# A change to a kernel

A Trainium2 kernel in Tile. Each change is traced through the code before it is run; then its result is given, and at the end why.

## The inputs

From the reference program:

~~~python
D_MODEL = 1024
BATCH = 1
SEQ = 1024
DEPTH = 2
DEC_BATCH = 1
DEC_SEQ = 32
PAST_LEN = 256
CHUNK = 64
Q_BLOCK = 128
PLE_DIM = 256
D_FF = 4 * D_MODEL
MLA_HEADS = 8
MLA_NOPE = 64
MLA_ROPE = 32
MLA_V = 64
MLA_Q_LORA = 384
MLA_KV_LORA = 256
MLA_SCALE = (MLA_NOPE + MLA_ROPE) ** -0.5
RET_HEADS = 8
RET_DK = 32
RET_DV = 64
D_MIX = MLA_HEADS * MLA_V + RET_HEADS * RET_DV
ROPE_THETA = 10000.0
EPS = 1e-6
NEG = -1e30
IN_SPLITS = (MLA_Q_LORA, MLA_KV_LORA, MLA_ROPE, RET_HEADS * RET_DK, RET_HEADS * RET_DK,
             RET_HEADS * RET_DV, RET_HEADS * RET_DV)
D_IN = sum(IN_SPLITS)
kernel_name = "hybrid_mla_retention_streaming_step"
_drawn_inputs = setup_inputs
def setup_inputs(seed: int = 0) -> dict:
    key = jax.random.key(seed)
    ks = jax.random.split(key, 24)
    f32 = jnp.float32
    def nrm(k, shape, scale=1.0):
        return jax.random.normal(k, shape, f32) * scale
    def gain(k, shape):
        return 1.0 + 0.05 * jax.random.normal(k, shape, f32)
    return {
        'x_prompt': nrm(ks[0], (BATCH, SEQ, D_MODEL)),
        'x_sample': nrm(ks[1], (DEC_BATCH, DEC_SEQ, D_MODEL)),
        'cache_ckv': nrm(ks[2], (DEPTH, DEC_BATCH, PAST_LEN, MLA_KV_LORA)),
        'cache_krope': nrm(ks[3], (DEPTH, DEC_BATCH, PAST_LEN, MLA_ROPE)),
        'state_ret': nrm(ks[4], (DEPTH, DEC_BATCH, RET_HEADS, RET_DK, RET_DV)),
        'p_prompt': nrm(ks[5], (DEPTH, BATCH, SEQ, PLE_DIM)),
        'p_sample': nrm(ks[6], (DEPTH, DEC_BATCH, DEC_SEQ, PLE_DIM)),
        'norm_mix_w': gain(ks[7], (DEPTH, D_MODEL)),
        'w_in': nrm(ks[8], (DEPTH, D_MODEL, D_IN), D_MODEL ** -0.5),
        'q_norm_w': gain(ks[9], (DEPTH, MLA_Q_LORA)),
        'w_uq': nrm(ks[10], (DEPTH, MLA_Q_LORA, MLA_HEADS * (MLA_NOPE + MLA_ROPE)), MLA_Q_LORA ** -0.5),
        'kv_norm_w': gain(ks[11], (DEPTH, MLA_KV_LORA)),
        'w_ukv': nrm(ks[12], (DEPTH, MLA_KV_LORA, MLA_HEADS * (MLA_NOPE + MLA_V)), MLA_KV_LORA ** -0.5),
        'ret_gn_w': gain(ks[13], (DEPTH, RET_HEADS * RET_DV)),
        'w_out': nrm(ks[14], (DEPTH, D_MIX, D_MODEL), D_MIX ** -0.5),
        'norm_ffn_w': gain(ks[15], (DEPTH, D_MODEL)),
        'w_ff1': nrm(ks[16], (DEPTH, D_MODEL, D_FF), D_MODEL ** -0.5),
        'w_ff2': nrm(ks[17], (DEPTH, D_FF, D_MODEL), D_FF ** -0.5),
        'norm_ple_w': gain(ks[18], (DEPTH, D_MODEL)),
        'w_ple_gate': nrm(ks[19], (DEPTH, D_MODEL, D_MODEL), D_MODEL ** -0.5),
        'w_ple_proj': nrm(ks[20], (DEPTH, PLE_DIM, D_MODEL), PLE_DIM ** -0.5),
        'final_norm_w': gain(ks[21], (D_MODEL,)),
    }
def setup_inputs(seed=0):
    import zlib
    import numpy as np
    out = dict(_drawn_inputs(seed))
    spreads = {}
    factors = {'q_norm_w': 8.0, 'norm_ple_w': 7.07}
    for name, (base, spread) in spreads.items():
        noise = np.random.default_rng([zlib.crc32(name.encode()), seed]).standard_normal(out[name].shape)
        drawn = base * np.exp(spread * noise) if base else spread * noise
        out[name] = __import__('jax').numpy.asarray(drawn.astype(out[name].dtype))
    for name, factor in factors.items():
        out[name] = (out[name] * factor).astype(out[name].dtype)
    return out
~~~

## The kernel

This version passes the check below. Parts that the changes do not touch are left out, as marked.

~~~python
import heapq
import math
from contextlib import ExitStack
import numpy as np
import concourse.bass as bass
import concourse.tile as tile
from concourse import mybir
from concourse._compat import with_exitstack
from concourse.masks import make_identity
F16 = mybir.dt.float16
F32 = mybir.dt.float32
AF = mybir.ActivationFunctionType
ALU = mybir.AluOpType
AX = mybir.AxisListType
P = 128
D = 1024
SEQ = 1024
DSEQ = 32
PAST = 256
NTOK = SEQ + DSEQ
DEPTH = 2
KT = D // P
QL = 384
KVL = 256
RP = 32
NH = 8
NOPE = 64
DV = 64
RDK = 32
EPS = 1e-6
PLE = 256
DFF = 4096
SA = 32.0
SW = 64.0
UN = 1.0 / (SA * SW)
SQ = 2.0
SK = 8.0
SV = 16.0
SP = math.log(1024.0)
SCALE = (NOPE + RP) ** -0.5
ESC = SCALE / (SQ * SK)
RQ = 4.0
RK = 8.0
RO = RQ * RK * SV
SST = RK * SV
TILES = [(i * P, P) for i in range(SEQ // P)] + [(SEQ, DSEQ)]
GROUPS = [(0, 384), (384, 384), (768, 288)]
C_COS, C_SIN, C_DEC, C_G128, C_GIN, C_GP, C_GS, C_MASK, C_N = 0, 288, 576, 592, 594, 596, 598, 600, 728
H_BLK, H_A, H_B, H_N = 0, 512, 640, 704
V_MIX, V_FFN, V_PLE, V_GN, V_L = 0, 8, 16, 24, 28
V_FIN = DEPTH * V_L
V_N = V_FIN + 8
U_Q, U_KV, U_UQ, U_RET, U_UKV, U_OUT, U_FF1, U_FF2, U_GATE, U_PROJ = 0, 8, 16, 22, 46, 50, 66, 130, 194, 210
U_L = 214
class Pipe:
    def __init__(self):
        self.now = 0.0
        self.n = 0
        self.q = []
    def spawn(self, gen, delay=0.0):
        heapq.heappush(self.q, (self.now + delay, self.n, gen))
        self.n += 1
    def _step(self):
        t, n, gen = heapq.heappop(self.q)
        self.now = max(self.now, t)
        d = next(gen, None)
        if d is not None:
            heapq.heappush(self.q, (self.now + d, n, gen))
    def poll(self):
        while self.q and self.q[0][0] <= self.now:
            self._step()
    def wait(self, done):
        while not done():
            self._step()
    def drain(self):
        while self.q:
            self._step()
@with_exitstack
def kernel_body(ctx, tc, xT, pT, wts, vecs, qnw, kvnw, cf, ch, cckT, ckrT, st_in,
                       yT, ckv_p, kr_p, st_p, ckv_s, kr_s, st_s):
    nc = tc.nc
    cpool = ctx.enter_context(tc.tile_pool(name="cpool", bufs=1))
    arena = ctx.enter_context(tc.tile_pool(name="arena", bufs=24))
    wpool = ctx.enter_context(tc.tile_pool(name="wpool", bufs=14))
    spool = ctx.enter_context(tc.tile_pool(name="spool", bufs=2))
    tpool = ctx.enter_context(tc.tile_pool(name="tpool", bufs=12))
    ppool = ctx.enter_context(tc.tile_pool(name="ppool", bufs=2))
    mpool = ctx.enter_context(tc.tile_pool(name="mpool", bufs=8))
    ps_mm = ctx.enter_context(tc.tile_pool(name="ps_mm", bufs=2, space=bass.MemoryType.PSUM))
    ps_mx = ctx.enter_context(tc.tile_pool(name="ps_mx", bufs=2, space=bass.MemoryType.PSUM))
    ps_st = ctx.enter_context(tc.tile_pool(name="ps_st", bufs=2, space=bass.MemoryType.PSUM))
    ps_o = ctx.enter_context(tc.tile_pool(name="ps_o", bufs=2, space=bass.MemoryType.PSUM))
    pipe = Pipe()
    def bank(kind):
        pool = {"mm": ps_mm, "mx": ps_mx, "st": ps_st, "o": ps_o}[kind]
        return pool.tile([P, 512], F32, tag=kind, name=kind)
    def slot(name):
        return arena.tile([P, 2, NTOK], F16, tag="a", name=name)
    def T(name="t"):
        return tpool.tile([P, 512], F32, tag="t", name=name)
    def U2(name="u"):
        u = tpool.tile([P, 512], F32, tag="t", name=name)
        return u[:, 0:256], u[:, 256:512]
    def PT(name="p"):
        return tpool.tile([P, 2, 512], F16, tag="t", name=name)
    def M(name="m"):
        return mpool.tile([P, 16], F32, tag="m", name=name)
    def mm(out, lhsT, rhs, start, stop):
        tc.keep_in_program_order(nc.tensor.matmul(out, lhsT, rhs, start=start, stop=stop))
        n = 1
        for d in rhs.shape[1:]:
            n *= d
        pipe.now += max(25.0, (4 if rhs.dtype == F32 else 1) * n / 2.4 + 2.5) / 1000.0
    def tr(out, in_, ident):
        tc.keep_in_program_order(nc.tensor.transpose(out, in_, ident))
        pipe.now += 0.11
    h = cpool.tile([P, KT, NTOK], F32, name="h")
    vec = cpool.tile([P, V_N], F32, name="vec")
    c = cpool.tile([P, C_N], F32, name="c")
    c16 = cpool.tile([P, H_N], F16, name="c16")
    wfirst = []
    for g0, gn in [(0, P), (P, P), (2 * P, 384), (640, 416)]:
        nc.sync.dma_start(out=h[:, :, g0:g0 + gn],
                          in_=xT[:, g0:g0 + gn].rearrange("(k p) t -> p k t", p=P))
        if g0 == 0:
            nc.sync.dma_start(out=vec, in_=vecs)
        if g0 == P:
            for k in range(KT):
                if k % 2 == 0:
                    stage = arena.tile([P, 2, 528], F32, tag="a", name="stage")
                nc.sync.dma_start(out=stage[:, k % 2, :QL], in_=wts[0, U_Q + k, :, 0:QL])
                wfirst.append(stage[:, k % 2])
    nc.scalar.dma_start(out=c, in_=cf)
    nc.scalar.dma_start(out=c16, in_=ch)
    id32 = cpool.tile([P, P], F32, name="id32")
    make_identity(nc, id32)
    id16 = cpool.tile([P, P], F16, name="id16")
    nc.vector.tensor_copy(id16, id32)
    ones = cpool.tile([P, P], F32, name="ones")
    nc.vector.memset(ones, 1.0)
    pw = cpool.tile([P, 8], F32, name="pw")
    nc.vector.memset(pw, -0.5)
    cosT = c[:, C_COS:C_COS + 288].rearrange("p (t d) -> p t d", t=9)
    sinT = c[:, C_SIN:C_SIN + 288].rearrange("p (t d) -> p t d", t=9)
    mask = c[:, C_MASK:C_MASK + P]
    blk = c16[:, H_BLK:H_BLK + 512].rearrange("p (h n) -> p h n", h=4)
    am = c16[:, H_A:H_A + P]
    bm = c16[:, H_B:H_B + 64]
    def vcol(i):
        return vec[:, i:i + 1]
    def split_a(hi, lo, src, scale):
        nc.scalar.activation(hi, src, AF.Copy, scale=scale)
        nc.vector.scalar_tensor_tensor(lo, src, scale, hi, op0=ALU.mult, op1=ALU.subtract)
    wcount = [0]
    def load_unit(layer, u, n=512, s=None):
        if s is None:
            s = spool.tile([P, 512], F32, tag="s", name="s")
            nc.sync.dma_start(out=s[:, :n], in_=wts[layer, u, :, 0:n])
        w = wpool.tile([P, 2, 512], F16, tag="w", name="w")
        wcount[0] += 1
        if wcount[0] % 3 == 0:
            nc.vector.tensor_scalar(w[:, 0, :n], s[:, :n], SW, None, op0=ALU.mult)
        else:
            nc.scalar.activation(w[:, 0, :n], s[:, :n], AF.Copy, scale=SW)
        nc.vector.scalar_tensor_tensor(w[:, 1, :n], s[:, :n], SW, w[:, 0, :n],
                                       op0=ALU.mult, op1=ALU.subtract)
        return w
    def three(ps, pairs):
        n = len(pairs)
        for i, (ah, al, bh, bl) in enumerate(pairs):
            mm(ps, ah, bh, start=(i == 0), stop=False)
            mm(ps, ah, bl, start=False, stop=False)
            mm(ps, al, bh, start=False, stop=(i == n - 1))
    def rstd_small(dst, src, n, eps, rows):
        nc.gpsimd.tensor_scalar(src[:rows, :n], src[:rows, :n], eps, None, op0=ALU.add)
        nc.gpsimd.tensor_tensor(dst[:rows, :n], src[:rows, :n], pw[:rows, :n], op=ALU.pow)
    def norm_first(t, xs):
        t0, tn = TILES[t]
        sq = [T("sq0"), T("sq1")]
        for i in range(2):
            nc.scalar.activation(sq[i].rearrange("p (k n) -> p k n", k=4)[:, :, :tn],
                                 h[:, 4 * i:4 * i + 4, t0:t0 + tn], AF.Square)
        yield
        ps = bank("mx")
        for k in range(KT):
            mm(ps[:tn, 0:1], sq[k // 4][:, (k % 4) * P:(k % 4) * P + tn], ones[:, 0:1], start=(k == 0), stop=(k == KT - 1))
        rs = M("rs")
        nc.vector.tensor_scalar(rs[:tn, 0:1], ps[:tn, 0:1], 1.0 / D, EPS, op0=ALU.mult, op1=ALU.add)
        nc.gpsimd.tensor_tensor(rs[:tn, 1:2], rs[:tn, 0:1], pw[:tn, 0:1], op=ALU.pow)
        diag = T("diag")
        nc.vector.tensor_scalar(diag[:tn, :tn], id32[:tn, :tn], rs[:tn, 1:2], SA, op0=ALU.mult, op1=ALU.mult)
        yield
        pb = bank("mx")
        mm(pb[:, :tn], ones[:tn, :], diag[:tn, :tn], start=True, stop=True)
        ys = [T("y0"), T("y1")]
        for k in range(KT):
            y = ys[k // 4][:, (k % 4) * P:(k % 4) * P + tn]
            nc.vector.scalar_tensor_tensor(y, h[:, k, t0:t0 + tn], vcol(V_MIX + k), pb[:, :tn],
                                           op0=ALU.mult, op1=ALU.mult)
            hi = xs[k][:, 0, t0:t0 + tn]
            nc.scalar.activation(hi, y, AF.Copy, scale=1.0)
            nc.gpsimd.tensor_tensor(xs[k][:, 1, t0:t0 + tn], y, hi, op=ALU.subtract)
        yield
    def norm_chain(rng, wbase, xs, done, final=None):
        g0, gn = rng
        acc = [T("acc0"), T("acc1")]
        for k in range(KT):
            a = acc[k % 2][:, :gn]
            if k < 2:
                nc.scalar.activation(a, h[:, k, g0:g0 + gn], AF.Square)
            else:
                sq = T("sq")
                nc.scalar.activation(sq[:, :gn], h[:, k, g0:g0 + gn], AF.Square)
                nc.vector.tensor_tensor(a, a, sq[:, :gn], op=ALU.add)
        yield 6.0
        tl = [(t0 - g0, tn) for t0, tn in TILES if g0 <= t0 < g0 + gn]
        ps = bank("mx")
        nt = len(tl)
        rs = M("rs")
        if tl[-1][1] < P:
            nc.gpsimd.memset(rs, 1.0)
        for j, (o, tn) in enumerate(tl):
            mm(ps[:tn, j:j + 1], acc[0][:, o:o + tn], ones[:, 0:1], start=True, stop=False)
            mm(ps[:tn, j:j + 1], acc[1][:, o:o + tn], ones[:, 0:1], start=False, stop=True)
        nf = nt if tl[-1][1] == P else nt - 1
        nc.vector.tensor_scalar(rs[:, :nf], ps[:, :nf], 1.0 / D, EPS, op0=ALU.mult, op1=ALU.add)
        if nf < nt:
            nc.vector.tensor_scalar(rs[:DSEQ, nf:nt], ps[:DSEQ, nf:nt], 1.0 / D, EPS, op0=ALU.mult, op1=ALU.add)
        nc.gpsimd.tensor_tensor(rs[:, 4:4 + nt], rs[:, :nt], pw[:, :nt], op=ALU.pow)
        diag = T("diag")
        for j, (o, tn) in enumerate(tl):
            nc.vector.tensor_scalar(diag[:tn, o:o + tn], id32[:tn, :tn], rs[:tn, 4 + j:5 + j],
                                    1.0 if final is not None else SA, op0=ALU.mult, op1=ALU.mult)
        yield 2.5
        pb = bank("mx")
        for j, (o, tn) in enumerate(tl):
            mm(pb[:, o:o + tn], ones[:tn, :], diag[:tn, o:o + tn], start=True, stop=True)
        for k in range(KT):
            y = T("y")
            nc.vector.scalar_tensor_tensor(y[:, :gn], h[:, k, g0:g0 + gn], vcol(wbase + k), pb[:, :gn],
                                           op0=ALU.mult, op1=ALU.mult)
            if final is not None:
                nc.sync.dma_start(out=final[k * P:(k + 1) * P, g0:g0 + gn], in_=y[:, :gn])
            else:
                hi = xs[k][:, 0, g0:g0 + gn]
                nc.scalar.activation(hi, y[:, :gn], AF.Copy, scale=1.0)
                eng = nc.vector if k % 2 else nc.gpsimd
                eng.tensor_tensor(xs[k][:, 1, g0:g0 + gn], y[:, :gn], hi, op=ALU.subtract)
        yield 6.0
        done.add(rng)
    def need(done, g):
        pipe.wait(lambda: GROUPS[g] in done)
    def fm_group(ps, wsl, xs, g, nk, order=None):
        g0, gn = GROUPS[g]
        three(ps[:, :gn], [wsl(k) + (xs[k][:, 0, g0:g0 + gn], xs[k][:, 1, g0:g0 + gn])
                           for k in (order or range(nk))])
    def wfm(units):
        def f(k):
            w = units[k // 4]
            o = (k % 4) * P
            return w[:, 0, o:o + P], w[:, 1, o:o + P]
        return f
    rot = [0]
    def any_bank():
        rot[0] = (rot[0] + 1) % 4
        return bank(("mm", "mx", "st", "o")[rot[0]])
    kr_c = cpool.tile([P, 2, PAST], F16, name="kr_c")
    sbar = cpool.tile([P, 2, 64], F32, name="sbar")
    sb16 = cpool.tile([P, 2, 2, 64], F16, name="sb16")
    ck_c = cpool.tile([P, 2, 2, PAST], F16, name="ck_c")
    nwt = cpool.tile([P, QL], F32, name="nwt")
    xs = [slot(f"x{k}") for k in range(KT)]
    xdone = set()
    nf = [norm_first(t, xs) for t in range(len(TILES))]
    for t in (0, 0, 0, 1, 1):
        next(nf[t])
    for L in range(DEPTH):
        vb = L * V_L
        nc.sync.dma_start(out=nwt, in_=qnw[L:L + 1, :].to_broadcast([P, QL]))
        ql = [slot(f"ql{k}") for k in range(3)]
        wu = [load_unit(L, U_Q + k, QL, wfirst[k] if L == 0 else None) for k in range(KT)]
        def ql_chain(t, t0, tn, ps, ql=ql):
            s = M("s")
            junk = T("junk")
            nc.scalar.activation(junk[:tn, :QL], ps[:tn, :QL], AF.Square, scale=QL ** -0.5, accum_out=s[:tn, 0:1])
            r = M("r")
            rstd_small(r, s, 1, EPS / (UN * UN), tn)
            qn = T("qn")
            nc.vector.scalar_tensor_tensor(qn[:tn, :QL], ps[:tn, :QL], r[:tn, 0:1], nwt[:tn], op0=ALU.mult, op1=ALU.mult)
            yield 2.5
            pt = bank("mx")
            for k in range(3):
                tr(pt[:, k * P:k * P + tn], qn[:tn, k * P:(k + 1) * P], id32[:tn, :tn])
            for k in range(3):
                split_a(ql[k][:, 0, t0:t0 + tn], ql[k][:, 1, t0:t0 + tn], pt[:, k * P:k * P + tn], SA)
        for t, (t0, tn) in enumerate(TILES):
            if L > 0:
                need(xdone, t // 3)
            else:
                if t == 0:
                    next(nf[1])
                    next(nf[2])
                if t + 2 < 9:
                    next(nf[t + 2])
                if t + 3 < 9:
                    next(nf[t + 3])
                if t > 0 and t + 1 < 9:
                    next(nf[t + 1])
            ps = bank("mm")
            three(ps[:tn, :QL], [(xs[k][:, 0, t0:t0 + tn], xs[k][:, 1, t0:t0 + tn], wu[k][:, 0, :QL], wu[k][:, 1, :QL])
                                 for k in range(KT)])
            pipe.spawn(ql_chain(t, t0, tn, ps))
            pipe.poll()
        nwt_ = nwt[:, :KVL]
        nc.sync.dma_start(out=nwt_, in_=kvnw[L:L + 1, :].to_broadcast([P, KVL]))
        ck = [slot(f"ck{k}") for k in range(2)]
        krn = slot("kr")
        nc.gpsimd.memset(krn[96:97, 0, :], 1.0)
        nc.gpsimd.memset(krn[96:97, 1, :], 0.0)
        wu = [load_unit(L, U_KV + k, 288) for k in range(KT)]
        def kv_chain(t, t0, tn, ps, ck=ck, krn=krn, L=L):
            s = M("s")
            junk = T("junk")
            nc.scalar.activation(junk[:tn, :KVL], ps[:tn, :KVL], AF.Square, scale=KVL ** -0.5, accum_out=s[:tn, 0:1])
            r = M("r")
            rstd_small(r, s, 1, EPS / (UN * UN), tn)
            cn = T("cn")
            kr = cn[:tn, 288:320]
            nc.scalar.activation(kr, ps[:tn, KVL:288], AF.Copy, scale=UN)
            a1, a2 = cn[:tn, 320:352], cn[:tn, 352:384]
            nc.vector.tensor_tensor(a1, kr, cosT[:tn, t, :], op=ALU.mult)
            nc.vector.tensor_tensor(a2.rearrange("p (s d) -> p s d", s=2),
                                    kr.rearrange("p (s d) -> p s d", s=2)[:, ::-1, :],
                                    sinT[:tn, t, :].rearrange("p (s d) -> p s d", s=2), op=ALU.mult)
            nc.vector.tensor_tensor(cn[:tn, 256:288], a1, a2, op=ALU.add)
            nc.vector.scalar_tensor_tensor(cn[:tn, :KVL], ps[:tn, :KVL], r[:tn, 0:1], nwt_[:tn], op0=ALU.mult, op1=ALU.mult)
            if t < 8:
                nc.sync.dma_start(out=ckv_p[L, t0:t0 + tn, :], in_=cn[:tn, 0:KVL])
                nc.sync.dma_start(out=kr_p[L, t0:t0 + tn, :], in_=cn[:tn, 256:288])
            else:
                nc.sync.dma_start(out=ckv_s[L], in_=cn[:tn, 0:KVL])
                nc.sync.dma_start(out=kr_s[L], in_=cn[:tn, 256:288])
            yield 2.5
            pt = bank("st")
            for k in range(2):
                tr(pt[:, k * P:k * P + tn], cn[:tn, k * P:(k + 1) * P], id32[:tn, :tn])
            tr(pt[0:32, 256:256 + tn], cn[:tn, 256:288], id32[:tn, :tn])
            for k in range(2):
                split_a(ck[k][:, 0, t0:t0 + tn], ck[k][:, 1, t0:t0 + tn], pt[:, k * P:k * P + tn], SA)
            split_a(krn[64:96, 0, t0:t0 + tn], krn[64:96, 1, t0:t0 + tn], pt[0:32, 256:256 + tn], SK)
        for t, (t0, tn) in enumerate(TILES):
            ps = bank("mm")
            three(ps[:tn, :288], [(xs[k][:, 0, t0:t0 + tn], xs[k][:, 1, t0:t0 + tn], wu[k][:, 0, :288], wu[k][:, 1, :288])
                                  for k in range(KT)])
            pipe.spawn(kv_chain(t, t0, tn, ps))
            pipe.poll()
        s = spool.tile([P, 512], F32, tag="s", name="s")
        nc.sync.dma_start(out=s.rearrange("p (k t) -> p k t", k=2), in_=cckT[L].rearrange("(k p) t -> p k t", p=P))
        split_a(ck_c[:, 0], ck_c[:, 1], s.rearrange("p (k t) -> p k t", k=2), SA)
        s = spool.tile([P, 512], F32, tag="s", name="s")
        nc.sync.dma_start(out=s[64:96, :PAST], in_=ckrT[L])
        split_a(kr_c[64:96, 0], kr_c[64:96, 1], s[64:96, :PAST], SK)
        if L == 0:
            nc.gpsimd.memset(kr_c[96:97, 0, :], 1.0)
            nc.gpsimd.memset(kr_c[96:97, 1, :], 0.0)
        Q = [[slot(f"q{p}{i}") for i in range(2)] for p in range(4)]
        wu = [load_unit(L, U_UQ + i, 384) for i in range(6)]
        def q_chain(t, t0, tn, hf, ps, Q=Q):
            qs = T("qs")
            nc.scalar.activation(qs[:tn, :384], ps[:tn, :384], AF.Copy, scale=UN * SQ)
            qv = qs[:tn, :384].rearrange("p (h d) -> p h d", h=4)
            qr = qv[:, :, 64:96]
            ab = T("ab")
            a1 = ab[:tn, 0:128].rearrange("p (h d) -> p h d", h=4)
            a2 = ab[:tn, 128:256].rearrange("p (h s d) -> p h s d", h=4, s=2)
            nc.vector.tensor_tensor(a1, qr, cosT[:tn, t:t + 1, :].to_broadcast([tn, 4, RP]), op=ALU.mult)
            nc.vector.tensor_tensor(a2, qr.rearrange("p h (s d) -> p h s d", s=2)[:, :, ::-1, :],
                                    sinT[:tn, t:t + 1, :].rearrange("p o (s d) -> p o s d", s=2)
                                    .to_broadcast([tn, 4, 2, 16]), op=ALU.mult)
            nc.vector.tensor_tensor(qr, a1, ab[:tn, 128:256].rearrange("p (h d) -> p h d", h=4), op=ALU.add)
            yield 2.0
            pt = bank("st")
            for j in range(4):
                tr(pt[:96, j * P:j * P + tn], qs[:tn, j * 96:(j + 1) * 96], id32[:tn, :tn])
            for i in range(2):
                qp = Q[2 * hf + i]
                src = pt[:96, i * 256:(i + 1) * 256].rearrange("p (h n) -> p h n", h=2)[:, :, :tn]
                split_a(qp[0][:96, :, t0:t0 + tn], qp[1][:96, :, t0:t0 + tn], src, 1.0)
        for t, (t0, tn) in enumerate(TILES):
# ... lines 390 to 396 left out
        def ret_step(hf, t, t0, tn, ps, wvg, mrh, L=L, vb=vb):
# ... lines 398 to 403 left out
            nc.vector.tensor_tensor(v82(r2[:tn]), v82(ps[:tn, :256])[:, :, ::-1, :],
                                    sinT[:tn, t:t + 1, :].rearrange("p o (s d) -> p o s d", s=2)
                                    .to_broadcast([tn, 8, 2, 16]), op=ALU.mult)
            nc.gpsimd.tensor_tensor(r1[:tn], r1[:tn], r2[:tn], op=ALU.add)
            nc.vector.tensor_tensor(v8(qk[:tn]), v8(r1[:tn]),
                                    c[:tn, C_DEC + 8 * hf:C_DEC + 8 * hf + 8].unsqueeze(2).to_broadcast([tn, 8, RP]),
                                    op=ALU.mult)
            kt = ppool.tile([P, 2, 128], F16, tag="kt", name="kt", bufs=3)
            nc.vector.tensor_copy(kt[:tn, 0], qk[:tn, 128:256])
            nc.vector.tensor_tensor(kt[:tn, 1], qk[:tn, 128:256], kt[:tn, 0], op=ALU.subtract)
            vt = ppool.tile([P, 2, 256], F16, tag="vt", name="vt", bufs=2)
# ... lines 415 to 419 left out
            fq = ppool.tile([P, 2, 2, 128], F16, tag="fq", name="fq", bufs=2)
# ... lines 421 to 460 left out
            else:
                nc.vector.tensor_tensor(sbar[:, hf, :], pu[:, 0:64], sbar[:, hf, :], op=ALU.add)
            if t >= 7:
                so = ppool.tile([P, 64], F32, tag="so", name="so")
# ... lines 465 to 474 left out
            mu = M("mu")
            nc.vector.tensor_reduce(mu[:tn, 0:4], v4(po[:tn, :256]), axis=AX.X, op=ALU.add)
            nc.vector.tensor_scalar(mu[:tn, 0:4], mu[:tn, 0:4], 1.0 / DV, None, op0=ALU.mult)
            cen, sq = U2("cen")
            nc.vector.tensor_tensor(v4(cen[:tn]), v4(po[:tn, :256]),
                                    mu[:tn, 0:4].unsqueeze(2).to_broadcast([tn, 4, DV]), op=ALU.subtract)
            nc.scalar.activation(sq[:tn], cen[:tn], AF.Square, scale=DV ** -0.5)
            nc.vector.tensor_reduce(mu[:tn, 4:8], v4(sq[:tn]), axis=AX.X, op=ALU.add)
            r = M("r")
            nc.gpsimd.tensor_scalar(mu[:tn, 4:8], mu[:tn, 4:8], EPS * RO * RO, None, op0=ALU.add)
            nc.gpsimd.tensor_tensor(r[:tn, 0:4], mu[:tn, 4:8], pw[:tn, 0:4], op=ALU.pow)
            nc.gpsimd.tensor_tensor(cen[:tn], cen[:tn], sil[:tn], op=ALU.mult)
# ... lines 487 to 498 left out
        def first(gen):
            d, v = next(gen)
            def rest():
                yield d
                yield from gen
            r = rest()
            next(r)
            return d, v, r
        for hf in range(2):
            ub = U_RET + 12 * hf
            wqk = [load_unit(L, ub + i) for i in range(4)]
            wvg = [load_unit(L, ub + 4 + k) for k in range(KT)]
            mr[2 * hf] = slot(f"mr{2 * hf}")
            mr[2 * hf + 1] = slot(f"mr{2 * hf + 1}")
            for t, (t0, tn) in enumerate(TILES):
                xk = [(xs[k][:, 0, t0:t0 + tn], xs[k][:, 1, t0:t0 + tn]) for k in range(KT)]
                ps = bank("mm")
                three(ps[:tn, :256], [xk[k] + (wqk[k // 2][:, 0, (k % 2) * 256:(k % 2) * 256 + 256],
                                               wqk[k // 2][:, 1, (k % 2) * 256:(k % 2) * 256 + 256]) for k in range(KT)])
                d, (vt, th, sil), gen = first(ret_step(hf, t, t0, tn, ps, wvg, mr[2 * hf:2 * hf + 2]))
                pipe.spawn(gen, d)
                pipe.poll()
                pv = bank("mm")
                three(pv[:tn, :512], [xk[k] + (wvg[k][:, 0, :], wvg[k][:, 1, :]) for k in range(KT)])
                split_a(vt[:tn, 0], vt[:tn, 1], pv[:tn, 0:256], SV * UN)
                nc.scalar.activation(th[:tn], pv[:tn, 256:512], AF.Tanh, scale=0.5 * UN)
                nc.vector.scalar_tensor_tensor(sil[:tn], th[:tn], 1.0, pv[:tn, 256:512], op0=ALU.add, op1=ALU.mult)
                pipe.poll()
        def kv_proj(p, st, L=L, ck=ck, krn=krn):
# ... lines 528 to 531 left out
            VK = [slot(f"v{p}{i}") for i in range(2)]
# ... lines 533 to 567 left out
        def max_pass(p, i, st, Q=Q):
# ... lines 569 to 588 left out
            m16 = ppool.tile([P, 16], F16, tag="m16", name="m16", bufs=2)
            nc.vector.tensor_tensor(mt[:, 4:8], mt[:, 4:8], mt[:, 9:13], op=ALU.max)
            nc.vector.tensor_scalar(m16[:, 0:8], mt[:, 0:8], -1.0, SP / ESC, op0=ALU.mult, op1=ALU.add)
            nc.vector.tensor_scalar(m16[:DSEQ, 8:9], mt[:DSEQ, 8:9], -1.0, SP / ESC, op0=ALU.mult, op1=ALU.add)
            yield
            for b in range(3):
# ... lines 595 to 658 left out
        def o_chain(p, j, o):
            if ma[p] is None:
                ma[p] = slot(f"ma{p}")
            q0 = j * 256
            pt = bank("mm")
            for qq in range(2):
                tr(pt[:, qq * P:(qq + 1) * P], o[:, qq * P:(qq + 1) * P], id32)
            split_a(ma[p][:, 0, q0:q0 + 256], ma[p][:, 1, q0:q0 + 256], pt[:, 0:256], SA / SV)
            yield 0.0
# ... lines 668 to 715 left out
        def chunk(gen):
            next(gen, None)
            pipe.poll()
        def run_all(gen):
            for _ in gen:
                pipe.poll()
        def out_part(ps, w, src, m, g):
            g0, gn = GROUPS[g]
            fm_group(ps, lambda k: (w[:, 0, k * P:(k + 1) * P], w[:, 1, k * P:(k + 1) * P]), src, g, 4)
            hh = h[:, m, g0:g0 + gn]
            nc.vector.scalar_tensor_tensor(hh, ps[:, :gn], UN, hh, op0=ALU.mult, op1=ALU.add)
        def out_ret(L=L):
            un = {}
            for g, m in [(0, m) for m in range(8)] + [(g, m) for m in range(8) for g in (1, 2)]:
                if m not in un:
                    un[m] = load_unit(L, U_OUT + 2 * m + 1)
                out_part(bank("mm"), un[m], mr, m, g)
                yield
# ... lines 734 to 774 left out
        run_all(fill)
        x2 = [slot(f"x2{k}") for k in range(KT)]
        x2done = set()
        un = {}
        for g, (g0, gn) in enumerate(GROUPS):
            for m in range(KT):
                if m not in un:
                    un[m] = load_unit(L, U_OUT + 2 * m)
# ... lines 783 to 788 left out
        for q in range(4):
            rr = [slot(f"r{m}") for m in range(8)]
            if q == 2:
                pp = [slot(f"pp{k}") for k in range(2)]
                for k in range(2):
                    for g0, gn in GROUPS:
                        s = spool.tile([P, 512], F32, tag="s", name="s")
                        nc.sync.dma_start(out=s[:, :gn], in_=pT[L, k * P:(k + 1) * P, g0:g0 + gn])
                        split_a(pp[k][:, 0, g0:g0 + gn], pp[k][:, 1, g0:g0 + gn], s[:, :gn], SA)
            for mb in range(2):
# ... lines 799 to 802 left out
                for g, m in its:
# ... lines 804 to 808 left out
                    ps = any_bank()
                    fm_group(ps, wfm(un[m]), x2, g, KT)
                    a, b = T("ra"), T("rb")
                    nc.scalar.activation(a[:, :gn], ps[:, :gn], AF.Relu, scale=UN)
                    nc.scalar.activation(b[:, :gn], a[:, :gn], AF.Square)
                    nc.vector.tensor_copy(rr[m][:, 0, g0:g0 + gn], b[:, :gn])
                    nc.gpsimd.tensor_tensor(rr[m][:, 1, g0:g0 + gn], b[:, :gn], rr[m][:, 0, g0:g0 + gn], op=ALU.subtract)
                    pipe.poll()
            if q == 3:
                x3 = [slot(f"x3{k}") for k in range(KT)]
            for mb in range(2):
                outer = q == 3 and mb == 1
# ... lines 821 to 823 left out
                for g, m in its:
# ... lines 825 to 827 left out
                    ps = any_bank()
                    fm_group(ps, wfm(un[m]), rr, g, KT)
                    hh = h[:, m, g0:g0 + gn]
                    nc.vector.scalar_tensor_tensor(hh, ps[:, :gn], 1.0 / SW, hh, op0=ALU.mult, op1=ALU.add)
                    pipe.poll()
                    if outer and m == 7:
# ... lines 834 to 836 left out
        if not last:
            xs = [slot(f"x{k}") for k in range(KT)]
            xdone = set()
        for mb in range(2):
# ... lines 841 to 843 left out
            for g, (g0, gn) in enumerate(GROUPS):
                for m in ms:
# ... lines 846 to 850 left out
                    ps = any_bank()
                    fm_group(ps, wfm(un[m]), x3, g, KT)
                    th = T("th")
                    nc.scalar.activation(th[:, :gn], ps[:, :gn], AF.Tanh, scale=0.5 * UN)
                    gt = T("gt")
                    nc.vector.scalar_tensor_tensor(gt[:, :gn], th[:, :gn], 1.0, pj[:, :gn], op0=ALU.add, op1=ALU.mult)
                    hh = h[:, m, g0:g0 + gn]
                    nc.vector.scalar_tensor_tensor(hh, gt[:, :gn], 0.5 * UN, hh, op0=ALU.mult, op1=ALU.add)
                    pipe.poll()
                if mb == 1:
# ... lines 861 to 866 left out
_INS = ["xT", "pT", "wts", "vecs", "qnw", "kvnw", "cf", "ch", "cckT", "ckrT", "st_in"]
_OUTS = [((D, NTOK), "float32"), ((DEPTH, SEQ, KVL), "float32"), ((DEPTH, SEQ, RP), "float32"),
# ... lines 869 to 898 left out
def _units(i):
    f = np.float32
    L = DEPTH
    w = np.zeros((L, U_L, P, 512), f)
    win = i["w_in"].reshape(L, KT, P, -1)
    w[:, U_Q:U_Q + 8, :, :384] = win[..., 0:384]
    w[:, U_KV:U_KV + 8, :, :288] = win[..., 384:672]
# ... lines 906 to 915 left out
    def fm(a):
        K, N = a.shape[1:]
        return a.reshape(L, K // 512, 4, P, N // P, P).transpose(0, 4, 1, 3, 2, 5).reshape(L, -1, P, 512)
# ... lines 919 to 944 left out
def kernel(**inputs):
# ... lines 946 to 950 left out
    for name in _INS:
        a = lay[name]
        arrays[f"in_{name}_dram"] = a
        args.append(nc.dram_tensor(f"in_{name}_dram", a.shape, mybir.dt.from_np(a.dtype), kind="ExternalInput").ap())
    for i, (shape, dtype) in enumerate(_OUTS):
        args.append(nc.dram_tensor(f"out_{i}_dram", shape, mybir.dt.from_np(np.dtype(dtype)), kind="ExternalOutput").ap())
# ... lines 957 to 964 left out
~~~

## The check

Each version is built for the chip and then run in the instruction-level simulator with its race detector on. The run must end, and the outputs must be finite and agree with the reference within bounds. A version can fail by a data race, a semaphore race, a deadlock, NaN or inf, wrong values, a read of memory that it has not written, or a refusal by the build. The simulator fills memory that was never written with NaN and refuses most reads of bytes that still belong to an earlier tile. Tile gives a tile its slot at its first write; tiles of one tag take their slots in the order in which the code first writes them, while other ready work may be reordered; a deadlock over slots is found when the kernel is built. The race detector takes semaphore waits and drains, with what follows from them, as order. Queue order serves between TensorE's matmuls and transposes, except in the row-tile case below; on another engine it does not order a compute instruction's write after an earlier compute instruction's read, whatever the distance. It also counts as data races, when nothing orders them, two engines on one PSUM bank and 32-partition quadrant, reads included; two matmuls from different row tiles of one tiling mode into one bank and quadrant; and two Pool instructions in which different Q7 cores both read or both write the same 16 partitions, the cores being counted from each operand's start partition. A wait on an engine's compute instruction covers its earlier compute instructions. Most reads of SBUF or PSUM bytes last written under another tensor's name are refused, padding included.

## Change 1, to the kernel above

~~~diff
--- before.py
+++ after.py
@@ -180,10 +180,12 @@
         for i in range(2):
             nc.scalar.activation(sq[i].rearrange("p (k n) -> p k n", k=4)[:, :, :tn],
                                  h[:, 4 * i:4 * i + 4, t0:t0 + tn], AF.Square)
+        nc.vector.tensor_tensor(sq[0], sq[0], sq[1], op=ALU.add)
+        nc.vector.tensor_tensor(sq[0][:, 0:256], sq[0][:, 0:256], sq[0][:, 256:512], op=ALU.add)
         yield
         ps = bank("mx")
-        for k in range(KT):
-            mm(ps[:tn, 0:1], sq[k // 4][:, (k % 4) * P:(k % 4) * P + tn], ones[:, 0:1], start=(k == 0), stop=(k == KT - 1))
+        for k in range(2):
+            mm(ps[:tn, 0:1], sq[0][:, k * P:k * P + tn], ones[:, 0:1], start=(k == 0), stop=(k == 1))
         rs = M("rs")
         nc.vector.tensor_scalar(rs[:tn, 0:1], ps[:tn, 0:1], 1.0 / D, EPS, op0=ALU.mult, op1=ALU.add)
         nc.gpsimd.tensor_tensor(rs[:tn, 1:2], rs[:tn, 0:1], pw[:tn, 0:1], op=ALU.pow)
~~~

### Trace

1. The diff has one hunk, in `norm_first`, with two parts.
- Two VectorE adds after the Square loop: `sq[0] += sq[1]` over the whole tile, then `sq[0][:, 0:256] += sq[0][:, 256:512]`. They touch two tpool tiles, tag "t", [128, 512] fp32.
- The matmul loop falls from 8 trips to 2. Of `sq` it reads only `sq[0][:, k * P:k * P + tn]`, and it writes `ps[:tn, 0:1]`, bank tag "mx". `sq[1]` loses its TensorE readers. No tile, tag or pool size changes.

2. Who writes `sq`. `sq = [T("sq0"), T("sq1")]` makes fresh tiles on each call. The only writer before the adds is `nc.scalar.activation(sq[i].rearrange("p (k n) -> p k n", k=4)[:, :, :tn], ...)`. With k=4, n = 512/4 = 128. Chunk k covers columns 128k to 128k+tn-1.

3. Which tn occur. `TILES` holds (0,128) to (896,128), then (1024, 32). `nf = [norm_first(t, xs) for t in range(len(TILES))]` builds 9 generators. Is the first segment of `nf[8]` actually traced? In layer 0, `if t + 3 < 9: next(nf[t + 3])` at t = 5 gives 8 < 9, so the first `next(nf[8])` runs the squares and the new adds with tn = 32. At t = 6 `next(nf[t + 2])` runs its matmuls, and at t = 7 `next(nf[t + 1])` its last segment.

4. First, middle and last full trips: t = 0, 4, 7, tn = 128. Each activation writes columns 0-127, 128-255, 256-383, 384-511, all 2048 bytes per partition, on all 128 partitions. The first add reads only written bytes. Afterwards chunk j holds squares of h chunks j and j+4. The second add gives chunk 0 = h chunks 0, 4, 2, 6 and chunk 1 = 1, 5, 3, 7. The matmuls k = 0 (`start` true) and k = 1 (`stop` true) sum both over partitions, so all 8 chunks are counted once. The value matches the old sum up to fp32 rounding order.

5. Last trip: t = 8, tn = 32. The activations write columns 0-31, 128-159, 256-287, 384-415 of each tile: 128 of 512 columns, 512 of 2048 bytes. The old matmuls read `(k % 4) * P:(k % 4) * P + tn`, exactly those columns. The new `nc.vector.tensor_tensor(sq[0], sq[0], sq[1], op=ALU.add)` carries no `:tn` slice and reads columns 0-511 of both tiles. Are columns 32-127, 160-255, 288-383, 416-511 written under the names sq0 and sq1 before that read? No instruction between `T("sq0")` and the add writes them.

6. What those bytes hold. Tag "t" has `bufs=12`. Before `nf[8]` starts, `nf[0]` to `nf[7]` have taken 16 sq tiles alone, plus diag, y0 and y1 tiles, and `ql_chain` has taken junk and qn tiles. That exceeds 12, so slots have been recycled. The unwritten columns either still belong to an earlier tile, whose read the simulator refuses, or were never written. Both are a read of memory this tile has not written, and the gap exists whichever slot is given.

7. Would the stray values reach an output if the read were allowed? The adds are column-wise. The second add maps 256-287 onto 0-31 and 384-415 onto 128-159. The matmuls read 0-31 and 128-159 only. Stray columns stay among themselves, so wrong values are not the outcome; the fault is the read itself. The second add reads `sq[0]` columns that the first add wrote, so it comes later and adds nothing new.

8. Legality. Both adds have two SBUF fp32 inputs starting at partition 0, the same quadrant. The Trainium skill, page "VectorE: DVE Perf Modes", ties its hang case and the NCC_IBIR297 refusal to inputs starting on different partitions; neither applies here. The second add writes 0:256 in place and reads the disjoint 256:512. The matmul has lhsT [128, tn], rhs [128, 1], output one column in one bank.

9. Ordering and slots. ScalarE write, VectorE add, VectorE add, TensorE read all go through `sq` tiles whose dependencies Tile tracks, including the same-engine read after write that the same page warns needs a semaphore. The six removed matmuls carried the wait on the `sq[1]` activation; the first add now carries it, and the matmuls wait on the adds. `sq[1]` is released after the first add, earlier than before. The adds depend only on the two activations just before them, so no new slot cycle forms. `pipe.now` advances about 0.15 less per tile, which may shift when `ql_chain` resumes by at most a poll; its second segment needs only an "mx" bank and its own `qn`.

10. Weighing. Tiles 0 to 7 are exact and fully written. No build refusal, race or deadlock was found. The one fault is certain on every schedule: at t = 8 the first add reads 384 columns per tile that sq0 and sq1 never wrote, in recycled slots. The run is expected to stop there with a refused read.

Verdict before the run: it reads memory that it has not written, or goes out of bounds (chance of passing: 4 in 100).

### Result

The version read memory that it had not written, or went out of bounds.

~~~text
RuntimeError: Attempt to read data for sbuf tensor sq0_648 (id: 106) accessed memory that's potentially conflicting with
  - sq0_478 (line 100, id: 86)
~~~

## Trying a fix

Step 5 found this fault: for the 32-token tile the first add reads all 512 columns of both tiles, 384 of them unwritten. The message names sq0_648 as the tensor read and sq0_478 as the earlier tile still owning bytes of that slot, as step 6 foresaw. Both adds must keep to the :tn columns of each chunk.

~~~diff
--- before.py
+++ after.py
@@ -181,6 +181,7 @@
             nc.scalar.activation(sq[i].rearrange("p (k n) -> p k n", k=4)[:, :, :tn],
                                  h[:, 4 * i:4 * i + 4, t0:t0 + tn], AF.Square)
-        nc.vector.tensor_tensor(sq[0], sq[0], sq[1], op=ALU.add)
-        nc.vector.tensor_tensor(sq[0][:, 0:256], sq[0][:, 0:256], sq[0][:, 256:512], op=ALU.add)
+        sv = [q.rearrange("p (k n) -> p k n", k=4) for q in sq]
+        nc.vector.tensor_tensor(sv[0][:, :, :tn], sv[0][:, :, :tn], sv[1][:, :, :tn], op=ALU.add)
+        nc.vector.tensor_tensor(sv[0][:, 0:2, :tn], sv[0][:, 0:2, :tn], sv[0][:, 2:4, :tn], op=ALU.add)
         yield
         ps = bank("mx")
~~~

Each add now reads exactly the columns that the two activations wrote: 4 chunks of 32 for the last tile, all 512 columns for the eight full ones. The two matmuls read chunks 0 and 1 up to tn, which the second add writes. No tile, tag or buffer count changes. The strided three-dimensional views match those of the activations. What remains is a small risk of a later fault in the run that the refused read had hidden. Chance of passing: 93 in 100.

The patched version passed the check.

The pass confirms that keeping both adds to `:tn` removes the refused read and that no second fault was hidden behind it; the patched version was not run on a chip. The patch cures the fault: it keeps the two adds and the two-matmul loop, adds no order and gives nothing up. The two adds were not tested apart. The printed lines show no other place to mend.

## Why change 1 failed

The rule comes from the check: most reads of bytes last written under another tensor's name are refused, whether or not the values reach an output. In the original kernel the matmuls protected these lines, since they read only `(k % 4) * P:(k % 4) * P + tn`, inside the written columns.

By the code only the checker objects: stray columns land on stray columns (not run on a chip).

The trace in hindsight. Step 5 decided it, with step 3 showing that `nf[8]` is reached. The message settles step 6's open choice for `sq0`: a recycled slot, not never-written memory.

Step 9's "about 0.15 less per tile" stands: `mm` adds 25.0 / 1000 = 0.025 per matmul here, and six were removed. One sentence of step 9 is inexact: only four of the old matmuls, k = 4 to 7, read `sq[1]`, not all six that were removed. Its "needs only" is false, since the second segment of `ql_chain` also reads `id32` and writes the `ql[k]` tiles of `arena`. The remark on timing was loosely argued; the patched version keeps the two-matmul loop and passes.

Step 8 ties the hang case to "different partitions"; the Trainium skill's page "VectorE: DVE Perf Modes" puts it in terms of start quadrants. Both inputs start at partition 0, so the step's conclusion holds. No step rested on left-out lines, and no second fault was named.

To carry over. When an op is added that reads a tile whose writer is sliced by a loop-dependent size such as `:tn`, run the shortest trip and check that the new read stays inside the slice that was written.
